# A change to a kernel

A Trainium2 kernel in raw Bass. Each change is traced through the code before it is run; then its result is given, and at the end why.

## The inputs

From the reference program:

~~~python
D_MODEL = 1024
BATCH = 1
SEQ = 512
DEPTH = 2
N_EVEN = (DEPTH + 1) // 2
N_ODD = DEPTH // 2
EPS = 1e-6
NEG_INF = -1e30
Q_BLOCK = 128
FOX_WIDTH = D_MODEL // 2
FOX_HEAD_DIM = 64
FOX_HEADS = FOX_WIDTH // FOX_HEAD_DIM
SC_WIDTH = D_MODEL - FOX_WIDTH
SC_GROUPS = SC_WIDTH // 64
SC_K = 3
AB_IN = 3 * FOX_WIDTH + FOX_HEADS + 3 * SC_WIDTH
LRU_WIDTH = D_MODEL
LRU_BW = 256
LRU_BLOCKS = LRU_WIDTH // LRU_BW
RG_CONV_K = 4
RG_C = 8.0
RG_MIN_RAD = 0.9
RG_MAX_RAD = 0.999
MEM_LEN = 256
MEM_HEADS = 4
MEM_HEAD_DIM = D_MODEL // MEM_HEADS
D_FF = ((8 * D_MODEL // 3 + 255) // 256) * 256
D_MIX = D_MODEL
POOL_WIDTH = D_MIX // 4
POOL_WINDOWS = (2, 4, 8, 16)
POOL_GROUP_DIM = POOL_WIDTH // len(POOL_WINDOWS)
NSA_WIDTH = D_MIX - POOL_WIDTH
N_Q_HEADS = 8
HEAD_DIM = NSA_WIDTH // N_Q_HEADS
N_KV_GROUPS = 2
HEADS_PER_GROUP = N_Q_HEADS // N_KV_GROUPS
KV_WIDTH = N_KV_GROUPS * HEAD_DIM
N_BRANCHES = 3
CMP_STRIDE = 16
CMP_BLOCK = 2 * CMP_STRIDE
SLC_BLOCK = 64
WINDOW = 512
def setup_inputs(seed=0):
    out = dict(first_inputs(seed))
    for name, value in second_inputs(seed + 1).items():
        if name != "x":
            out[name + "_2"] = value
    return out
def setup_inputs(seed=0):
    import zlib
    import numpy as np
    out = dict(_drawn_inputs(seed))
    spreads = {}
    factors = {'g_mix_post': 2.668,
     'g_cross_pre': 3.039,
     'g_cross_post': 2.722,
     'g_ffn_pre': 2.776,
     'g_ffn_post': 3.911,
     'c_conv_b': 3.164,
     'c_b_a': 39.359,
     'c_b_i': 8.0,
     'pool_scale_2': 22.623,
     'cmp_pos_k_2': 90.331,
     'cmp_k_w1_2': 2.841,
     'cmp_k_w2_2': 2.874,
     'cmp_pos_v_2': 33.072,
     'ln1_b_2': 3.445,
     'b_gate_2': 2.855}
    for name, (base, spread) in spreads.items():
        noise = np.random.default_rng([zlib.crc32(name.encode()), seed]).standard_normal(out[name].shape)
        drawn = base * np.exp(spread * noise) if base else spread * noise
        out[name] = jnp.asarray(drawn.astype(out[name].dtype))
    for name, factor in factors.items():
        out[name] = (out[name] * factor).astype(out[name].dtype)
    return out
~~~

## The kernel

This version passes the check below. Parts that the changes do not touch are left out, as marked.

~~~python
from contextlib import ExitStack
import numpy as np
import concourse.bass as bass
from concourse import mybir
F32 = mybir.dt.float32
F32R = mybir.dt.float32r
BF16 = mybir.dt.bfloat16
ALU = mybir.AluOpType
ACT = mybir.ActivationFunctionType
AX = mybir.AxisListType
S = 512
D = 1024
NT = 4
# ... lines 14 to 22 left out
NSTG = 3
NWR = 3
USZ = 2048
# ... lines 26 to 54 left out
    def __init__(self, sem, by=1):
        self.sem, self.by, self.n, self.points, self.known = sem, by, 0, {}, False
    def up(self, *point):
        self.n += self.by
        self.name(*point)
        return self.by
# ... lines 61 to 65 left out
    def at(self, *point):
        return self.sem, self.points[point] if self.known else self.by
# ... lines 68 to 74 left out
    def wait_ge(self, sem, value):
        if self.met.get(sem.name, 0) < value:
            self.met[sem.name] = value
            self.e.wait_ge(sem, value)
# ... lines 79 to 91 left out
        for k0 in range(0, nk, 2):
# ... lines 93 to 97 left out
        for k0 in range(0, 8, 2):
# ... lines 99 to 123 left out
        for k0 in (0, 4):
# ... lines 125 to 134 left out
    for k0 in (0, 4):
# ... lines 136 to 139 left out
    for k0 in (4, 6, 0, 2):
# ... lines 141 to 157 left out
def build(nc, T, out):
    with ExitStack() as ctx:
# ... lines 160 to 165 left out
        STG = sb("STG", [128, NSTG, USZ])
        WR = sb("WR", [128, NWR, 2, USZ], F32R)
# ... lines 168 to 185 left out
        P = ctx.enter_context(nc.psum_tensor("P", [128, 8, 512], F32))
# ... lines 187 to 191 left out
        mm, ac, ve = counter("matmul_done"), counter("scalar_done"), counter("vector_done")
# ... lines 193 to 200 left out
        U = {u[0]: n for n, u in enumerate(units)}
        nsplit = [0, 0]
        H4 = lambda z, k: HT[:, z, k, :]
        tbank = lambda s, t, half: 4 + 2 * (t % 2) + half if s in ("fox", "lru") else 2 * t + half
        ybank = lambda t: P[:, 2 * t:2 * t + 2, :]
        tcol = lambda t: slice(t * 128, (t + 1) * 128)
# ... lines 207 to 211 left out
        F_QA = BIG[:, 0:4096].rearrange("p (h n) -> p h n", h=8)
        F_KA = BIG[:, 4096:8192].rearrange("p (h n) -> p h n", h=8)
# ... lines 214 to 220 left out
        X_Q = BIG[:, 0:4096].rearrange("p (k n) -> p k n", k=NK)
        X_K = BIG[:, 4096:6144].rearrange("p (k n) -> p k n", k=NK)
# ... lines 223 to 233 left out
        N_QP = BIG[:, 0:4096].rearrange("p (h n) -> p h n", h=8)
        N_KP = BIG[:, 4096:6144].rearrange("p (z g n) -> p z g n", z=2, g=2)
# ... lines 236 to 254 left out
        down_units = lambda s, nk: [(s, "d", k0) for k0 in ((4, 6, 0, 2) if s == "fox" else range(0, nk, 2))]
        rms = {"start": (False, True, 2), "fox": (True, True, 4), "x0": (True, True, 2), "f0": (True, True, 2),
               "lru": (True, True, 4), "x1": (True, True, 2), "f1": (True, False, 2)}
# ... lines 258 to 264 stand in the diff
        def earlier(s, t, n=1):
            p = ORDER[s[0]].index(t) - n
            return ORDER[s[0]][p] if p >= 0 else None
        def fox_items():
            return [dict(t=t, heads=hs, kext=128 * (t + 1), diag=128 * t, first=hs[0] == 0, last=hs[-1] == 7, obanks=(t % 2,),
                         qk=[[(F_QA[:, h, tcol(t)], F_KA[:, h, 0:128 * (t + 1)])] for h in hs],
# ... lines 271 to 274 left out
        def cross_items():
            return [dict(t=t, heads=(h,), kext=256, diag=None, first=h == 0, last=h == 3,
                         obanks=(O_BANK[t % 2], O_BANK[t % 2] + 1),
                         qk=[[(X_Q[:, 2 * h + j, tcol(t)], X_K[:, 2 * h + j, :]) for j in range(2)]],
# ... lines 279 to 281 left out
        def nsa_items():
            return [dict(t=t, br=br, heads=hs, kext=128 * (t + 1), diag=128 * t, first=hs[0] == 0, last=hs[-1] == 7,
                         obanks=(N_OB(br), N_OB(br) + 1),
                         qk=[[(N_QP[:, h, tcol(t)], N_KP[:, br, h // 4, 0:128 * (t + 1)])] for h in hs],
                         sum=[STAT[:, 16 + 16 * (t % 2) + 8 * br + h:17 + 16 * (t % 2) + 8 * br + h] for h in hs],
                         o=[P[:, N_OB(br) + h // 4, (h % 4) * 96:(h % 4) * 96 + 96] for h in hs],
                         v=[[N_V[:, br, j, (h // 4) * 96:(h // 4) * 96 + 96] for j in range(t + 1)] for h in hs])
                    for t in ORDER["n"] for br in range(2)
                    for hs in (heads_of(t, h0) for h0 in range(0, 8, len(heads_of(t, 0))))]
# ... lines 291 to 296 stand in the diff
            items = items_of[s]()
            n = len(items)
# ... lines 299 to 310 left out
        def same_heads(items, i):
# ... lines 312 to 318 stand in the diff
            sp.dma_start(CST[:, :], T["consts"]).then_inc(consts_in.sem, consts_in.up("consts"))
            def tiles(*ts):
                for t in ts:
                    sp.dma_start(X[:, t, :], T["x"][0, tcol(t), :]).then_inc(x_in[t].sem, x_in[t].up("x"))
            tiles(0, 1)
            for n, (_, srcs, p, k, w) in enumerate(units):
                if n == 2:
                    tiles(2, 3)
                if n >= NSTG:
                    g.wait_ge(*ac.at("hi", n - NSTG))
                    g.wait_ge(*ve.at("lo", n - NSTG))
                dst = STG[0:p, n % NSTG, 0:k * w].rearrange("p (z k n) -> p z k n", z=len(srcs), k=k // len(srcs))
                for z, src in enumerate(srcs):
                    sp.dma_start(dst[:, z], src).then_inc(landed[n % NSTG].sem, landed[n % NSTG].up())
                landed[n % NSTG].name("unit", n)
            for t in range(NT):
                g.wait_ge(*ve.at("f5", "x", t))
                sp.dma_start(out[0, tcol(t), :], X[:, t, :]).then_inc(stored.sem, stored.up())
# ... lines 337 to 399 left out
        def tensor(pe):
# ... lines 401 to 403 left out
            def room(b, *until):
                for count, point in held[b]:
                    g.wait_ge(*count.at(*point))
                held[b] = list(until)
                return b
            def pick(banks, *until):
                n = turns.get(banks, 0)
                turns[banks] = n + 1
                return room(banks[n % len(banks)], *until)
            ALL = (0, 1, 2, 3, 4, 5, 6, 7)
            def mm3(o, lh, ll, rh, rl, first, last):
                pe.matmul(o, lh, rh, start=first, stop=False)
                pe.matmul(o, lh, rl, start=False, stop=False)
                return pe.matmul(o, ll, rh, start=False, stop=last)
            def tr(o, i, n=128):
                return pe.transpose(o, i, IDENT[0:n, 0:n])
            def take(name):
                n = U[name]
                _, _, _, k, w = units[n]
                g.wait_ge(*ve.at("lo", n))
                return [WR[:, n % NWR, z, 0:k * w].rearrange("p (k n) -> p k n", k=k) for z in range(2)]
# ... lines 425 to 431 left out
            def turn(s, t):
                g.wait_ge(*ve.at(s, "xn" if s in rms and rms[s][1] else "x", t))
                src = turn_src(s, t)
                for half in range(2):
                    b = room(tbank(s, t, half), (ve, (s, "lo", t, half)))
                    for j in range(4):
                        k = 4 * half + j
                        last = tr(P[:, b, j * 128:(j + 1) * 128], src[:, k * 128:(k + 1) * 128])
                    last.then_inc(mm.sem, mm.up(s, "T", t, half))
            def first_feats(blocks, prev):
# ... lines 442 to 448 left out
                for part in ([(i, 0, 256) for i in range(halves)], [(i, 256, 512) for i in range(halves)] +
                             [(i, 0, 512) for i in range(halves, 4)]):
                    for i, lo, hi in part:
                        name, c, point, reader = blocks[i]
                        if hi == 256:
                            for t in turn_at.get(i, ()):
                                turn(prev, t)
                            g.wait_ge(*ve.at(prev, "lo", 1, 1))
                        else:
# ... lines 458 to 460 left out
                            g.wait_ge(*ve.at(prev, "lo", 3, 1))
                        w = take(name)
                        b = room(i, reader) if lo == 0 else i
                        for k in range(NK):
                            last = mm3(P[:, b, lo:hi], w[0][:, k, c:c + 128], w[1][:, k, c:c + 128],
                                       HT[:, 0, k, lo:hi], HT[:, 1, k, lo:hi], k == 0, k == NK - 1)
                        last.then_inc(mm.sem, mm.up(*(point if hi == 512 else ("half", *point))))
# ... lines 468 to 502 stand in the diff
            ht_operand = lambda k: (H4(0, k), H4(1, k))
# ... lines 504 to 515 stand in the diff
                        last.then_inc(mm.sem, mm.up(s, "O", t, j0))
                for i, a, b_, c_, ends in att_steps(s):
                    if hook:
# ... lines 519 to 533 left out
                    if b_:
                        j0 = i - 2
                        b = pick(tbank, (ve if turned_by_vector(b_, j0) else ac, (s, "tc", j0)))
                        where[s, "t", j0] = b
                        g.wait_ge(*ac.at(s, "e", j0))
                        for j in range(len(b_["heads"]) * b_["kext"] // 128):
                            last = tr(P[:, b, j * 128:(j + 1) * 128], PB[j0 % NP][:, j * 128:(j + 1) * 128])
                        last.then_inc(mm.sem, mm.up(s, "t", j0))
                    if c_:
                        j0 = i - 3
# ... lines 544 to 547 left out
                        g.wait_ge(*(ve if turned_by_vector(c_, j0) else ac).at(s, "tc", j0))
                        nj = c_["kext"] // 128
                        for n, o in enumerate(c_["o"]):
                            for j in range(nj):
                                c = (n * nj + j) * 128
                                last = pe.matmul(o, PTB[j0 % NP][:, c:c + 128], c_["v"][n][j], start=j == 0, stop=j == nj - 1)
                        last.then_inc(mm.sem, mm.up(s, "o", j0))
# ... lines 555 to 561 stand in the diff
                    for half in range(2):
                        b = pick(ALL, (ve, ("mem", l, "lo", t, half)))
# ... lines 564 to 572 left out
            def fox():
# ... lines 574 to 614 left out
                    last.then_inc(mm.sem, mm.up("fox", "v", k0))
                    drop(("fox", "v", k0))
                memory_turn(0)
                for c in range(4):
                    w = take(("fox", "qk", c))
                    for j in range(2):
                        i = 4 * j + c
                        b = where["fox", "qk", i] = pick(ALL, (ac, ("fox", "qk", i)), (ve, ("fox", "qk", i)))
                        feat([z[:, NK * j:NK * j + NK] for z in w], 0, 128, b, ("fox", "qk", i))
                    drop(("fox", "qk", c))
# ... lines 625 to 631 stand in the diff
                g.wait_ge(*ve.at("mem", l, "lo", 1, 1))
# ... lines 633 to 653 left out
                g.wait_ge(*ve.at(prev, "lo", 3, 1))
                turns[ALL] = 4
                for c in range(4):
                    w = take((s, "q", c))
                    for j in range(2):
                        i = 2 * c + j
                        b = where[s, "q", i] = pick(ALL, (ac, (s, "q", i)))
# ... lines 661 to 667 stand in the diff
                    if i == 0:
# ... lines 669 to 702 left out
            def nsa(l, prev):
# ... lines 704 to 730 left out
                def second(z):
                    b = where[s, "second", z] = pick(ALL, (ve, (s, "second", z)))
                    g.wait_ge(*ve.at(s, "gh", z))
                    if z == 0:
                        last = pe.matmul(P[0:96, b, 0:62], W2[:, 2 * l, :], N_GH, start=True, stop=True)
                    else:
                        for gg in range(2):
                            last = pe.matmul(P[0:31, b, gg * 96:(gg + 1) * 96], N_GH[:, gg * 31:(gg + 1) * 31], W2[:, 2 * l + 1, :],
                                             start=True, stop=True)
                    last.then_inc(mm.sem, mm.up(s, "second", z))
# ... lines 741 to 757 left out
                head("k", 0, 0, "k", ve)
# ... lines 759 to 767 stand in the diff
                    for k in range(NK):
# ... lines 769 to 778 left out
                def scores(t):
                    b = where[s, "cs", t] = pick((2, 3), (ve, (s, "s8", t)))
                    g.wait_ge(*ve.at(s, "second", 1))
                    g.wait_ge(*ac.at(s, "q", 5))
                    for h in range(8):
                        gg = h // 4
                        last = pe.matmul(P[:, b, h * 31:(h + 1) * 31], N_Q[:, h, tcol(t)], N_KCMP[:, gg * 31:(gg + 1) * 31],
                                         start=True, stop=True)
                    last.then_inc(mm.sem, mm.up(s, "cs", t))
                def cmp_turn(t):
                    for q in range(2):
                        b = where[s, "ct", t, q] = pick((4, 5), (ac, (s, "cpt", t, q)))
                        g.wait_ge(*ve.at(s, "p8", t))
                        for hh in range(4):
                            last = tr(P[0:31, b, hh * 128:(hh + 1) * 128], N_S8[:, 4 * q + hh, :])
                        last.then_inc(mm.sem, mm.up(s, "ct", t, q))
                def cmp_out(t):
                    room(0, (ve, (s, "co", t)))
                    room(1, (ve, (s, "co", t)))
                    g.wait_ge(*ac.at(s, "cpt", t, 1))
                    for h in range(8):
                        last = pe.matmul(P[:, h // 4, (h % 4) * 96:(h % 4) * 96 + 96],
                                         N_CPT[:, h // 4, (h % 4) * 128:(h % 4 + 1) * 128], N_VCMP[:, h // 4, :],
                                         start=True, stop=True)
                    last.then_inc(mm.sem, mm.up(s, "co", t))
                def hook(i):
                    for part, t in nsa_hook(i):
                        if part == "scores":
                            scores(t)
                        if part == "turn":
# ... lines 809 to 819 stand in the diff
# ... lines 820 to 850 left out
        for l in range(2):
            for i in range(2):
                for half in range(2):
                    rows = slice(64 * half, 64 * half + 64)
# ... lines 855 to 869 stand in the diff
# ... lines 870 to 875 left out
            def turn(s, t):
                for half in range(2):
                    ks = slice(4 * half, 4 * half + 4)
# ... lines 879 to 885 stand in the diff
                    if post:
# ... lines 887 to 892 left out
                        if between and s not in ("fox", "lru"):
# ... lines 894 to 899 stand in the diff
# ... lines 900 to 917 left out
            def down(s, nk, prepare=None, plain=False):
                names = down_units(s, nk)
                for i in range(len(names) - 2):
# ... lines 921 to 923 left out
# ... lines 924 to 937 stand in the diff
# ... lines 938 to 940 left out
                        if s == "fox" and j == 2:
                            g.wait_ge(*ve.at("fox", "ybs", 2))
                        a.copy(PTB[j % NP][:, 0:kx], P[:, where[s, "t", j], 0:kx]).then_inc(ac.sem, ac.up(s, "tc", j))
# ... lines 944 to 954 left out
                    for it in ends:
# ... lines 956 to 958 left out
                        for j0 in range(0, nk, 4):
                            m = min(4, nk - j0)
# ... lines 961 to 966 stand in the diff
# ... lines 967 to 991 left out
            def fox():
# ... lines 993 to 1009 left out
                        a.copy(F_C[j], P[:, where["fox", "c", i], :]).then_inc(ac.sem, ac.up("fox", "c", i))
# ... lines 1011 to 1028 left out
                for c in range(4):
                    for i in (c, 4 + c):
                        dst = (F_QA, F_KA)[i // 4][0:64, 2 * (i % 4), :]
                        g.wait_ge(*mm.at("fox", "qk", i))
                        ps = P[0:64, where["fox", "qk", i], :]
                        if i < 4:
                            g.wait_ge(*ve.at("fox", "cum"))
                            g.wait_ge(*cum_in.at("k"))
                            a.mul(dst, ps, 0.125).then_inc(ac.sem, ac.up("fox", "qk", i))
                        else:
                            g.wait_ge(*ve.at("fox", "yb", 3))
# ... lines 1040 to 1054 stand in the diff
                for c in range(4):
                    for j in range(2):
                        i = 2 * c + j
                        g.wait_ge(*mm.at(s, "k", i))
                        a.copy(X_K[:, i, :], P[:, where[s, "k", i], 0:MEM_L]).then_inc(ac.sem, ac.up(s, "k", i))
# ... lines 1060 to 1063 left out
                for c in range(4):
                    for j in range(2):
                        i = 2 * c + j
                        g.wait_ge(*mm.at(s, "q", i))
# ... lines 1068 to 1074 stand in the diff
                turn(prev, 2)
                turn(prev, 3)
                after(down_units(prev, 8 if prev[0] in "xn" else 22)[-1])
                def prepare(k):
# ... lines 1079 to 1081 left out
                    if k >= 12:
                        g.wait_ge(*mm.at(s, "group", (k - 8) // 2 * 2))
                    elif k >= 4:
                        g.wait_ge(*mm.at(s, "u", 21))
                    a.copy(slot(k), ACTS[:, k, :]).then_inc(ac.sem, ac.up(s, "slot", k))
# ... lines 1087 to 1104 left out
            def lru():
# ... lines 1106 to 1149 left out
                def gelu(n):
                    for j in range(2):
                        i = 2 * n + j
                        g.wait_ge(*mm.at("lru", "g", i))
                        g.wait_ge(*ve.at("lru", "e2", i))
                        fn(L_GE[:, i % 4, :], P[:, where["lru", "g", i], :], ACT.Gelu_apprx_tanh, "lru", "g", i)
                def result(i):
                    g.wait_ge(*ve.at("lru", "y", i))
                    g.wait_ge(*mm.at("lru", "g", 7))
                    a.copy(H4(0, i), L_Y[:, i, :]).then_inc(ac.sem, ac.up("lru", "ys", i))
# ... lines 1160 to 1175 left out
                after(("lru", "ai", 1))
# ... lines 1177 to 1184 stand in the diff
                after(("lru", "ai", 3))
# ... lines 1186 to 1197 left out
            def nsa(l, prev):
# ... lines 1199 to 1203 left out
                def head(name, i, whole, part, point, by=None):
# ... lines 1205 to 1207 left out
                    if by:
                        a.mul(whole, ps[0:96, :], by).then_inc(ac.sem, ac.up())
                        a.mul(part[j:j + 32, :], ps[96:128, :], by).then_inc(ac.sem, ac.up(s, point, i))
# ... lines 1211 to 1220 left out
                def gelu(z):
                    g.wait_ge(*ve.at(prev, "x", 3))
                    g.wait_ge(*mm.at(s, "cmp", z, 16))
                    fn(N_GT[z], P[0:62, where[s, "cmp", z], 0:96], ACT.Gelu_apprx_tanh, s, "gh", z)
# ... lines 1225 to 1243 left out
                for i in range(2):
                    g.wait_ge(*mm.at(s, "p", i))
                    g.wait_ge(*ve.at(s, "bv", 1))
                    a.copy(N_U[:, i, 16:528], P[:, where[s, "p", i], :]).then_inc(ac.sem, ac.up(s, "pu", i))
# ... lines 1248 to 1259 left out
                def scores(t):
                    g.wait_ge(*ve.at(s, "s8m", t))
                    fn(N_S8, N_S8, ACT.Exp, s, "e8", t)
                def cmp_turn(t):
                    for q in range(2):
                        g.wait_ge(*mm.at(s, "ct", t, q))
                        if earlier(s, t) is not None:
                            g.wait_ge(*mm.at(s, "co", earlier(s, t)))
# ... lines 1268 to 1283 stand in the diff
            cross(0)
# ... lines 1285 to 1292 left out
            nsa(1, "f4")
# ... lines 1294 to 1308 stand in the diff
                if op1 is None:
# ... lines 1310 to 1320 left out
            def turn(s, t):
                for half in range(2):
                    ks = slice(4 * half, 4 * half + 4)
                    ps = P[:, tbank(s, t, half), :].rearrange("p (j n) -> p j n", j=4)
                    g.wait_ge(*ac.at(s, "hi", t, half))
                    rest(HT[:, 1, ks, tcol(t)], ps, HT[:, 0, ks, tcol(t)], s, "lo", t, half)
            def scaled(s, t):
# ... lines 1328 to 1334 stand in the diff
                        xn = norm_buf[t % n]
# ... lines 1336 to 1344 left out
                        if turned is not None:
# ... lines 1346 to 1351 stand in the diff
                col = lambda i: STAT[:, 4 * i + t:4 * i + t + 1]
                z = XN[:, t % 2, :]
                g.wait_ge(*mm.at(s, "y", t))
                if t >= 2:
                    g.wait_ge(*ac.at(s, "sq", t - 2))
                    g.wait_ge(*ve.at(s, "xg", t - 2))
                v.scalar_tensor_tensor(
                    out=z.rearrange("p (a n) -> p a n", a=2), in0=X[:, t, :].rearrange("p (a n) -> p a n", a=2), scalar=ALPHA,
                    in1=ybank(t), op0=ALU.mult, op1=ALU.add, accum_out=col(0)).then_inc(ve.sem, ve.up(s, "yfree", t))
# ... lines 1361 to 1373 left out
            def down(s, nk, prepare=None, plain=False):
                names = down_units(s, nk)
                for i in range(len(names) - 2):
                    if prepare:
                        for k in (2 * i + 6, 2 * i + 7):
                            prepare(k)
# ... lines 1380 to 1389 stand in the diff
                        hook(i)
                    if it:
                        h, nh, kx = it["heads"][0], len(it["heads"]), it["kext"]
                        g.wait_ge(*mm.at(s, "s", i))
                        if same_heads(items, i) is not None:
                            g.wait_ge(*ac.at(s, "e", same_heads(items, i)))
# ... lines 1396 to 1398 left out
                    if b_ and turned_by_vector(b_, i - 2):
                        j = i - 2
                        kx = len(b_["heads"]) * b_["kext"]
# ... lines 1402 to 1407 stand in the diff
                    for it in ends:
# ... lines 1409 to 1411 left out
                        for j0 in range(0, nk, 4):
                            m = min(4, nk - j0)
                            ps = P[:, where[s, "O", t, j0], 0:m * 128].rearrange("p (j n) -> p j n", j=m)
# ... lines 1415 to 1420 stand in the diff
                    ts(BC[:, t, :], BC[:, t, :], STAT[:, 88 + t:89 + t], None, ALU.mult, None, "mem", l, t)
            def memory_turn(l):
                for t in range(2):
                    for half in range(2):
                        for j in range(4):
                            k = 4 * half + j
                            hi_, lo_ = MT[:, 0, k, tcol(t)], MT[:, 1, k, tcol(t)]
                            g.wait_ge(*ac.at("mem", l, "hi", t, 4 * half + 3))
# ... lines 1429 to 1459 left out
            def fox():
# ... lines 1461 to 1497 left out
                g.wait_ge(*ve.now())
# ... lines 1499 to 1508 stand in the diff
                    for i in (c, 4 + c):
                        dst = (F_QA, F_KA)[i // 4][0:64, 2 * (i % 4) + 1, :]
                        g.wait_ge(*mm.at("fox", "qk", i))
                        ps = P[64:128, where["fox", "qk", i], :]
                        if i < 4:
                            g.wait_ge(*ve.at("fox", "cum"))
                            g.wait_ge(*cum_in.at("k"))
                            ts(dst, ps, 0.125, None, ALU.mult, None, "fox", "qk", i)
                        else:
# ... lines 1518 to 1526 stand in the diff
                        rest(H4(1, 4 + j), F_YB[j], H4(0, 4 + j), "fox", "ybs", j)
                def finish(it, j):
# ... lines 1529 to 1535 left out
                        g.wait_ge(*mm.at("fox", "O", earlier("fox", t, 2), 0))
# ... lines 1537 to 1543 stand in the diff
                for c in range(4):
# ... lines 1545 to 1554 left out
                def finish(it, j):
# ... lines 1556 to 1564 left out
                    tt(X_ON[:, t % 2, :].rearrange("p (b h d) -> p b h d", b=2, h=2),
# ... lines 1566 to 1572 stand in the diff
                turn(prev, 2)
                turn(prev, 3)
# ... lines 1575 to 1680 left out
            def nsa(l, prev):
# ... lines 1682 to 1704 left out
                def second(z):
                    b = where[s, "second", z]
                    g.wait_ge(*mm.at(s, "second", z))
                    if z == 0:
                        cp(N_KCMP, P[0:96, b, 0:62], s, "second", 0)
                    else:
                        cp(N_VCMP, P[0:31, b, 0:192].rearrange("p (g n) -> p g n", g=2), s, "second", 1)
# ... lines 1712 to 1754 left out
                    ve.name(s, "pooled", i)
# ... lines 1756 to 1764 stand in the diff
                    g.wait_ge(*mm.at(s, "v", t))
                    tt(GT[:, t, :], P[:, b, 384:408], BG[:, l, :], ALU.add, s, "gt", t)
                    cp(N_V[:, :, t, :], P[:, b, 0:384].rearrange("p (z n) -> p z n", z=2), s, "v", t)
                for i in range(2):
                    g.wait_ge(*ac.at(s, "yp", i))
# ... lines 1770 to 1776 left out
                def scores(t):
# ... lines 1778 to 1781 left out
                    else:
                        g.wait_ge(*mm.at(s, "pool", 1))
                        g.wait_ge(*ve.at(s, "yp", 1))
# ... lines 1785 to 1802 left out
                def cmp_out(t):
                    g.wait_ge(*mm.at(s, "co", t))
                    g.wait_ge(*ve.at(s, "w", t))
                    if earlier(s, t, 2) is not None:
                        g.wait_ge(*mm.at(s, "O", earlier(s, t, 2), 4))
                    tt(ov4(N_ON[:, t % 2, :]), ov(0), wv(m8), ALU.mult, s, "co", t)
                def finish(it, j):
# ... lines 1810 to 1819 left out
                    tt(ov4(N_TMP), ov(N_OB(br)), wv(w8), ALU.mult, s, "on", j)
# ... lines 1821 to 1837 stand in the diff
# ... lines 1838 to 1891 left out
~~~

## The check

Each version is built for the chip and then run in the instruction-level simulator with its race detector on. The run must end, and the outputs must be finite and agree with the reference within bounds. A version can fail by a data race, a semaphore race, a deadlock, NaN or inf, wrong values, a read of memory that it has not written, or a refusal by the build. The simulator fills memory that was never written with NaN and refuses most reads of bytes that still belong to an earlier tile. The race detector takes semaphore waits and drains, with what follows from them, as order. Queue order serves between TensorE's matmuls and transposes, except in the row-tile case below; on another engine it does not order a compute instruction's write after an earlier compute instruction's read, whatever the distance. It also counts as data races, when nothing orders them, two engines on one PSUM bank and 32-partition quadrant, reads included; two matmuls from different row tiles of one tiling mode into one bank and quadrant; and two Pool instructions in which different Q7 cores both read or both write the same 16 partitions, the cores being counted from each operand's start partition. A wait on an engine's compute instruction covers its earlier compute instructions. Most reads of SBUF or PSUM bytes last written under another tensor's name are refused, padding included.

## Change 1, to the kernel above

~~~diff
--- before.py
+++ after.py
@@ -258,7 +258,12 @@
         norm_buf = [XN[:, 0, :], XN[:, 1, :], BIG[:, 9216:10240], BIG[:, 10240:11264]]
         turn_src = lambda s, t: norm_buf[t % rms[s][2]] if s in rms and rms[s][1] else X[:, t, :]
         O_BANK = [0, 6]
-        FOX_YBS = {1: 2, 2: 3, 5: 0, 6: 1}
+        FOX_YBS = {3: 2, 4: 3, 5: 0, 6: 1}
+        SPLITS = {"f": {7: (("qk", 2), 0), 8: (("qk", 2), 1), 9: (("qk", 2), 2), 11: (("qk", 2), 3), 12: (("qk", 3), 0),
+                        13: (("qk", 3), 1), 14: (("qk", 3), 2), 15: (("qk", 3), 3)},
+                  "x": {3: (("q", 3), 0), 4: (("q", 3), 1), 5: (("q", 3), 2), 7: (("q", 3), 3)},
+                  "n": {9: (("v", 0), 0), 10: (("v", 0), 1), 11: (("v", 0), 2), 12: (("v", 0), 3), 27: (("v", 4), 0),
+                        28: (("v", 4), 1), 29: (("v", 4), 2), 30: (("v", 4), 3)}}
         N_OB = lambda br: O_BANK[1 - br]
         ORDER = {"f": (3, 2, 1, 0), "n": (3, 2, 1, 0), "x": (0, 1, 2, 3)}
         heads_of = lambda t, h0: range(h0, h0 + (4, 2, 1, 1)[t])
@@ -291,6 +296,7 @@
         items_of = {"fox": fox_items, "x0": cross_items, "x1": cross_items, "n0": nsa_items, "n1": nsa_items}
         s_banks = {"f": (2, 3, 4), "x": (2, 3), "n": (2, 3)}
         t_banks = {"f": (5, 6, 7), "x": (4, 5), "n": (4, 5)}
+        last_banks = {"f": (1,), "x": (6, 7), "n": (0, 1)}
         on_parts = {"f": (0, 4, F_ON), "x": (0, 8, X_ON), "n": (2, 6, N_ON)}
         where = {}
         def att_steps(s):
@@ -312,7 +318,7 @@
             return next((j for j in range(i - 1, -1, -1) if set(items[j]["heads"]) & set(items[i]["heads"])), None)
         turned_by_vector = lambda it, j: len(it["heads"]) == 4 or j % 2 == 1
         def nsa_hook(i):
-            parts = {"norm": (1, 8, 24, 38), "turn": (3, 16, 32, 40), "out": (5, 20, 36, 44), "scores": (None, 7, 23, 37)}
+            parts = {"scores": (2, 9, 23, 37), "norm": (3, 10, 24, 38), "turn": (5, 16, 32, 40), "out": (7, 20, 36, 44)}
             return [(part, ORDER["n"][at.index(i)]) for part, at in parts.items() if i in at]
         def sync(sp):
             g = Gate(sp)
@@ -468,35 +474,39 @@
                         where[point] = i
                         if hi == 512 and (i == 3 or blocks[i + 1][0] != name):
                             drop(name)
+            def out_groups(s, nk):
+                rows_of = [name[2] for name in down_units(s, nk)]
+                return [[k] for k in rows_of[:-2]] + [rows_of[-2:]]
+            def out_tile(s, nk, operand, points, t, n, plain=False):
+                groups = out_groups(s, nk)
+                if n == 0:
+                    free = (ve, (s, "yfree", t)) if s in rms else (ac, (s, "sq", t))
+                    room(2 * t, free)
+                    room(2 * t + 1, free)
+                for k0 in groups[n]:
+                    if k0 == nk - 2 and t >= 2 and not plain and s != "f5":
+                        turn(s, t - 2)
+                    w = take((s, "d", k0))
+                    for j in range(2):
+                        k = k0 + j
+                        g.wait_ge(*points(k, t))
+                        lh, ll = operand(k)
+                        for half in range(2):
+                            c = slice(half * 512, half * 512 + 512)
+                            last = mm3(P[:, 2 * t + half, :], lh[:, tcol(t)], ll[:, tcol(t)], w[0][:, j, c],
+                                       w[1][:, j, c], k == groups[0][0], k == groups[-1][-1] + 1)
+                return last
             def out_proj(s, nk, operand, points, first=range(NT), plain=False):
-                names = down_units(s, nk)
-                rows_of = [name[2] for name in names]
-                groups = [[k] for k in rows_of[:-2]] + [rows_of[-2:]]
-                for group in groups:
-                    last_group = len(group) == 2
-                    for t in first if group[0] == groups[0][0] else range(NT):
+                groups = out_groups(s, nk)
+                for n, group in enumerate(groups):
+                    for t in first if n == 0 else range(NT):
                         if callable(t):
                             t()
                             continue
-                        if group[0] == groups[0][0]:
-                            free = (ve, (s, "yfree", t)) if s in rms else (ac, (s, "sq", t))
-                            room(2 * t, free)
-                            room(2 * t + 1, free)
-                        for k0 in group:
-                            if k0 == nk - 2 and t >= 2 and not plain and s != "f5":
-                                turn(s, t - 2)
-                            w = take((s, "d", k0))
-                            for j in range(2):
-                                k = k0 + j
-                                g.wait_ge(*points(k, t))
-                                lh, ll = operand(k)
-                                for half in range(2):
-                                    c = slice(half * 512, half * 512 + 512)
-                                    last = mm3(P[:, 2 * t + half, :], lh[:, tcol(t)], ll[:, tcol(t)], w[0][:, j, c],
-                                               w[1][:, j, c], k == groups[0][0], k == groups[-1][-1] + 1)
-                        if last_group:
+                        last = out_tile(s, nk, operand, points, t, n, plain)
+                        if n == len(groups) - 1:
                             last.then_inc(mm.sem, mm.up(s, "y", t))
-                    if not last_group:
+                    if n < len(groups) - 1:
                         last.then_inc(mm.sem, mm.up(s, "group", group[0]))
                     for k0 in group:
                         drop((s, "d", k0))
@@ -504,12 +514,12 @@
             def attend(s, need, values, hook=None):
                 sbank, tbank = s_banks[s[0]], t_banks[s[0]]
                 items = items_of[s]()
-                def turn_result(t):
+                def turn_result(t, banks=None):
                     k0, nk, on = on_parts[s[0]]
                     g.wait_ge(*ve.at(s, "on", "x", t))
                     for j0 in range(0, nk, 4):
                         m = min(4, nk - j0)
-                        b = pick(tbank, (ve, (s, "olo", t, j0)))
+                        b = room(banks[j0 // 4], (ve, (s, "olo", t, j0))) if banks else pick(tbank, (ve, (s, "olo", t, j0)))
                         where[s, "O", t, j0] = b
                         for j in range(m):
                             last = tr(P[:, b, j * 128:(j + 1) * 128], on[:, t % 2, (j0 + j) * 128:(j0 + j + 1) * 128])
@@ -555,7 +565,7 @@
                     for it in ends:
                         if i < len(items) + 2 and not (s[0] == "n" and not it["br"]):
                             turn_result(it["t"])
-                return lambda: turn_result(items[-1]["t"])
+                return lambda: turn_result(items[-1]["t"], last_banks[s[0]])
             def memory_turn(l):
                 for t in range(2):
                     g.wait_ge(*ve.at("mem", l, t))
@@ -625,7 +635,7 @@
                 g.wait_ge(*cum_in.at("q"))
                 last_turn = attend("fox", lambda h: (ve if h % 2 else ac).at("fox", "qk", 4 + h // 2), ve.at("fox", "v", 3))
                 out_proj("fox", 8, ht_operand, lambda k, t: ve.at("fox", "ybs", k - 4) if k >= 4 else ve.at("fox", "olo", t, 0),
-                         [1, 2, last_turn, 3, 0], plain=True)
+                         [1, last_turn, 2, 3, 0], plain=True)
             def cross(l):
                 s, prev = f"x{l}", ("fox", "lru")[l]
                 turns[ALL] = 0
@@ -661,7 +671,7 @@
                         feat(w, 128 * j, 128, b, (s, "q", i))
                     drop((s, "q", c))
                 last_turn = attend(s, lambda h: ac.at(s, "q", 2 * h + 1), ve.at(s, "v", 3))
-                out_proj(s, 8, ht_operand, lambda k, t: ve.at(s, "olo", t, k // 4 * 4), [1, 0, last_turn, 2, 3])
+                out_proj(s, 8, ht_operand, lambda k, t: ve.at(s, "olo", t, k // 4 * 4), [1, last_turn, 0, 2, 3])
             def ffn(s, prev):
                 slot = lambda k: (RB4[:, 0, k, :], RB4[:, 1, k, :]) if k < 4 else (H4(0, (k - 4) % NK), H4(1, (k - 4) % NK))
                 for i in range(11):
@@ -759,9 +769,9 @@
                 hidden_turn(1)
                 head("k", 0, 1, "k", ve)
                 drop((s, "k", 0))
-                second(1)
                 head("k", 1, 0, "k", ve)
                 drop((s, "k", 1))
+                second(1)
                 ws = [take((s, "v", 0)), take((s, "v", 4))]
                 for t in range(NT):
                     b = where[s, "v", t] = pick(ALL, (ve, (s, "v", t)))
@@ -809,11 +819,12 @@
                             cmp_turn(t)
                         if part == "out":
                             cmp_out(t)
-                scores(ORDER["n"][0])
+                    if i == len(nsa_items()) + 1:
+                        out_tile(s, 8, ht_operand, points, 3, 0)
+                points = lambda k, t: ve.at(s, "yp", 1) if k < 2 else ve.at(s, "olo", t, 0 if k < 6 else 4)
                 g.wait_ge(*pw_zero.at("zeros", s))
                 last_turn = attend(s, lambda h: ve.at(s, "k", 2), ve.at(s, "v", 3), hook)
-                out_proj(s, 8, ht_operand, lambda k, t: ve.at(s, "yp", 1) if k < 2 else ve.at(s, "olo", t, 0 if k < 6 else 4),
-                         [1, 3, last_turn, 2, 0])
+                out_proj(s, 8, ht_operand, points, [1, last_turn, 2, 0])
             start()
             fox()
             cross(0)
@@ -855,15 +866,21 @@
                     pool_w.append((PW[rows, l, i, 64 * half:64 * half + 64], T["pool_w_2"][l, 2 * i + half]))
         def scalar(a):
             g = Gate(a)
-            def hi(n):
+            def hi(n, part=0, of=1):
                 _, _, p, k, w = units[n]
                 g.wait_ge(*landed[n % NSTG].at("unit", n))
                 if n >= NWR:
                     g.wait_ge(*mm.at("w", n - NWR))
-                a.copy(WR[0:p, n % NWR, 0, 0:k * w], STG[0:p, n % NSTG, 0:k * w]).then_inc(ac.sem, ac.up("hi", n))
-            def after(name):
+                cut = slice(part * k * w // of, (part + 1) * k * w // of)
+                a.copy(WR[0:p, n % NWR, 0, cut], STG[0:p, n % NSTG, cut]).then_inc(
+                    ac.sem, ac.up("hi", n, *((part,) if part < of - 1 else ())))
+            def after(name, part=0, of=1):
                 if U[name] + 3 < len(units):
-                    hi(U[name] + 3)
+                    hi(U[name] + 3, part, of)
+            def split_part(s, i):
+                if i in SPLITS[s[0]]:
+                    name, part = SPLITS[s[0]][i]
+                    after((s, *name), part, 4)
             def fn(o, i, f, *point, **kw):
                 a.activation(o, i, f, **kw).then_inc(ac.sem, ac.up(*point))
             def rstd(c, t, junk, src, *point):
@@ -879,7 +896,7 @@
                     g.wait_ge(*mm.at(s, "T", t, half))
                     ps = P[:, tbank(s, t, half), :].rearrange("p (j n) -> p j n", j=4)
                     a.copy(HT[:, 0, ks, tcol(t)], ps).then_inc(ac.sem, ac.up(s, "hi", t, half))
-            def norm_tile(s, t, between=None, turned=None):
+            def norm_tile(s, t, between=None, turned=None, middle=None):
                 if s in rms:
                     post, pre, n = rms[s]
                     xn = norm_buf[t % n]
@@ -894,6 +911,8 @@
                             between()
                         if turned is not None:
                             turn(s, turned)
+                    if middle:
+                        middle()
                     if pre:
                         if post:
                             g.wait_ge(*ve.at(s, "x", t))
@@ -924,14 +943,11 @@
                     after(names[i])
                 for t in range(NT):
                     norm_tile(s, t, (lambda: after(names[-2])) if t == NT - 1 else None,
-                              t - 1 if t in (1, 2) and not plain and s != "f5" else None)
-                if plain:
-                    after(names[-1])
-            def attend(s, hook=None):
+                              t - 1 if t in (1, 2) and not plain and s != "f5" else None,
+                              (lambda: after(names[-1])) if plain and t == NT - 1 else None)
+            def attend(s, tail=None):
                 items = items_of[s]()
                 for i, it, b_, c_, ends in att_steps(s):
-                    if hook:
-                        hook(i)
                     if b_ and not turned_by_vector(b_, i - 2):
                         j = i - 2
                         kx = len(b_["heads"]) * b_["kext"]
@@ -961,6 +977,9 @@
                             g.wait_ge(*mm.at(s, "O", t, j0))
                             ps = P[:, where[s, "O", t, j0], 0:m * 128].rearrange("p (j n) -> p j n", j=m)
                             a.copy(HT[:, 0, k0 + j0:k0 + j0 + m, tcol(t)], ps).then_inc(ac.sem, ac.up(s, "ohi", t, j0))
+                    split_part(s, i)
+                    if tail:
+                        tail(i)
             def memory_stats(l, junk):
                 for t in range(2):
                     g.wait_ge(*mem_in.at(l))
@@ -1040,15 +1059,13 @@
                             a.copy(dst, ps).then_inc(ac.sem, ac.up("fox", "qk", i))
                     if c < 2:
                         after(("fox", "qk", c))
-                def hook(i):
-                    if i in (4, 8):
-                        after(("fox", "qk", 2 if i == 4 else 3))
+                def tail(i):
                     if i in FOX_YBS:
                         j = FOX_YBS[i]
                         g.wait_ge(*mm.at("fox", "qk", 7))
                         g.wait_ge(*ve.at("fox", "yb", j))
                         a.copy(H4(0, 4 + j), F_YB[j]).then_inc(ac.sem, ac.up("fox", "ybs", j))
-                attend("fox", hook)
+                attend("fox", tail)
                 down("fox", 8, plain=True)
             def cross(l):
                 s, prev = f"x{l}", ("fox", "lru")[l]
@@ -1068,7 +1085,7 @@
                         a.mul(X_Q[:, i, :], P[:, where[s, "q", i], :], MEM_D ** -0.5).then_inc(ac.sem, ac.up(s, "q", i))
                     if c < 3:
                         after((s, "q", c))
-                attend(s, lambda i: after((s, "q", 3)) if i == 5 else None)
+                attend(s)
                 down(s, 8)
             def ffn(s, prev):
                 slot = lambda k: RB4[:, 0, k, :] if k < 4 else H4(0, (k - 4) % NK)
@@ -1177,8 +1194,8 @@
                 decay(0)
                 after(("lru", "g", 0))
                 gates(2)
+                gelu(0)
                 after(("lru", "ai", 2))
-                gelu(0)
                 gelu(1)
                 after(("lru", "g", 1))
                 gates(3)
@@ -1268,16 +1285,13 @@
                         else:
                             g.wait_ge(*mm.at(s, "pool", 1))
                         a.copy(N_CPT[:, q, :], P[0:31, where[s, "ct", t, q], :]).then_inc(ac.sem, ac.up(s, "cpt", t, q))
-                def hook(i):
-                    if i in (12, 20):
-                        after((s, "v", 0 if i == 12 else 4))
+                def tail(i):
                     for part, t in nsa_hook(i):
                         if part == "scores":
                             scores(t)
                         if part == "turn":
                             cmp_turn(t)
-                scores(ORDER["n"][0])
-                attend(s, hook)
+                attend(s, tail)
                 down(s, 8)
             start()
             fox()
@@ -1294,15 +1308,19 @@
             ffn("f5", "n1")
         def vector(v):
             g = Gate(v)
-            def lo(n):
+            def lo(n, part=0, of=1):
                 _, _, p, k, w = units[n]
-                g.wait_ge(*ac.at("hi", n))
-                cut = slice(0, k * w)
+                g.wait_ge(*ac.at("hi", n, *((part,) if part < of - 1 else ())))
+                cut = slice(part * k * w // of, (part + 1) * k * w // of)
                 v.tensor_tensor(WR[0:p, n % NWR, 1, cut], STG[0:p, n % NSTG, cut], WR[0:p, n % NWR, 0, cut].bitcast(F32),
-                                ALU.subtract).then_inc(ve.sem, ve.up("lo", n))
-            def after(name):
+                                ALU.subtract).then_inc(ve.sem, ve.up("lo", n, *((part,) if part < of - 1 else ())))
+            def after(name, part=0, of=1):
                 if U[name] + 3 < len(units):
-                    lo(U[name] + 3)
+                    lo(U[name] + 3, part, of)
+            def split_part(s, i):
+                if i in SPLITS[s[0]]:
+                    name, part = SPLITS[s[0]][i]
+                    after((s, *name), part, 4)
             def tt(o, x, y, op, *point):
                 v.tensor_tensor(o, x, y, op).then_inc(ve.sem, ve.up(*point))
             def ts(o, x, s1, s2, op0, op1, *point):
@@ -1328,7 +1346,7 @@
                 g.wait_ge(*ac.at(s, "rp", t))
                 g.wait_ge(*bc[1].at(s))
                 stt(norm_buf[t % rms[s][2]], X[:, t, :], STAT[:, 8 + t:9 + t], BC[:, 1, :], ALU.mult, ALU.mult, s, "xn", t)
-            def norm_tile(s, t, between=None, turned=None):
+            def norm_tile(s, t, between=None, turned=None, middle=None):
                 if s in rms:
                     post, pre, n = rms[s]
                     if post:
@@ -1346,6 +1364,8 @@
                             turn(s, turned)
                         if between and s not in ("fox", "lru"):
                             between()
+                    if middle:
+                        middle()
                     if pre:
                         scaled(s, t)
                     return
@@ -1380,10 +1400,9 @@
                     after(names[i])
                 for t in range(NT):
                     norm_tile(s, t, (lambda: after(names[-2])) if t == NT - 1 else None,
-                              t - 1 if t in (1, 2) and not plain and s != "f5" else None)
-                if plain:
-                    after(names[-1])
-            def attend(s, finish, hook=None):
+                              t - 1 if t in (1, 2) and not plain and s != "f5" else None,
+                              (lambda: after(names[-1])) if plain and t == NT - 1 else None)
+            def attend(s, finish, hook=None, tail=None):
                 items = items_of[s]()
                 for i, it, b_, c_, ends in att_steps(s):
                     if hook:
@@ -1402,6 +1421,8 @@
                         g.wait_ge(*mm.at(s, "t", j))
                         if j >= NP:
                             g.wait_ge(*mm.at(s, "o", j - NP))
+                        if s == "fox" and j == 3:
+                            g.wait_ge(*ve.at("fox", "ybs", 3))
                         cp(PTB[j % NP][:, 0:kx], P[:, where[s, "t", j], 0:kx], s, "tc", j)
                     if c_ and c_["last"]:
                         finish(c_, i - 3)
@@ -1415,6 +1436,9 @@
                             ks = slice(k0 + j0, k0 + j0 + m)
                             g.wait_ge(*ac.at(s, "ohi", t, j0))
                             rest(HT[:, 1, ks, tcol(t)], ps, HT[:, 0, ks, tcol(t)], s, "olo", t, j0)
+                    split_part(s, i)
+                    if tail:
+                        tail(i)
             def memory_stats(l):
                 for t in range(2):
                     g.wait_ge(*ac.at("mem", l, t))
@@ -1499,10 +1523,10 @@
                 ts(n8, c8, -1.0, None, ALU.mult, None, "fox", "neg_cum")
                 cp(CUM[:, :], c8, "fox", "cum")
                 memory_stats(0)
-                after(("fox", "v", 0))
                 for t in range(NT):
                     g.wait_ge(*mm.at("fox", "v", 4))
                     cp(F_V[:, t, :], P[:, where["fox", "v", t], :], "fox", "v", t)
+                after(("fox", "v", 0))
                 after(("fox", "v", 4))
                 memory_turn(0)
                 for c in range(4):
@@ -1518,9 +1542,7 @@
                             cp(dst, ps, "fox", "qk", i)
                     if c < 2:
                         after(("fox", "qk", c))
-                def hook(i):
-                    if i in (4, 8):
-                        after(("fox", "qk", 2 if i == 4 else 3))
+                def tail(i):
                     if i in FOX_YBS:
                         j = FOX_YBS[i]
                         g.wait_ge(*ac.at("fox", "ybs", j))
@@ -1537,7 +1559,7 @@
                     tt(F_ON[:, t % 2, :].rearrange("p (h d) -> p h d", h=8), P[:, t % 2, :].rearrange("p (h d) -> p h d", h=8),
                        rs.unsqueeze(2).broadcast_to([128, 8, 64]), ALU.mult, "fox", "on", j)
                     ve.name("fox", "on", "x", t)
-                attend("fox", finish, hook)
+                attend("fox", finish, tail=tail)
                 down("fox", 8, plain=True)
             def cross(l):
                 s, prev = f"x{l}", ("fox", "lru")[l]
@@ -1566,7 +1588,7 @@
                        P[:, b0:b0 + 2, :].rearrange("p b (h d) -> p b h d", h=2),
                        rs.rearrange("p (b h) -> p b h", b=2).unsqueeze(3).broadcast_to([128, 2, 2, 256]), ALU.mult, s, "on", j)
                     ve.name(s, "on", "x", t)
-                attend(s, finish, lambda i: after((s, "q", 3)) if i == 5 else None)
+                attend(s, finish)
                 down(s, 8)
             def ffn(s, prev, scale):
                 slot = lambda z, k: RB4[:, z, k, :] if k < 4 else H4(z, (k - 4) % NK)
@@ -1756,9 +1778,9 @@
                 key(0)
                 hidden(1)
                 key(1)
-                second(1)
                 after((s, "k", 0))
                 key(2)
+                second(1)
                 after((s, "k", 1))
                 for t in range(NT):
                     b = where[s, "v", t]
@@ -1821,17 +1843,16 @@
                     g.wait_ge(*ve.now())
                     tt(N_ON[:, t % 2, :], N_ON[:, t % 2, :], N_TMP, ALU.add, *((s, "on", "x", t) if br else ()))
                 def hook(i):
-                    if i in (12, 20):
-                        after((s, "v", 0 if i == 12 else 4))
+                    for part, t in nsa_hook(i):
+                        if part == "out":
+                            cmp_out(t)
+                def tail(i):
                     for part, t in nsa_hook(i):
                         if part == "scores":
                             scores(t)
                         if part == "norm":
                             cmp_norm(t)
-                        if part == "out":
-                            cmp_out(t)
-                scores(ORDER["n"][0])
-                attend(s, finish, hook)
+                attend(s, finish, hook, tail)
                 down(s, 8)
             start()
             fox()
~~~

### Trace

1. Hunks, in order.
- Tables: `FOX_YBS` moves items 2 and 3 to steps 3 and 4; `SPLITS` cuts conversions into quarters (STG, WR); `last_banks` names PSUM banks.
- `nsa_hook`: scores (2, 9, 23, 37), norm (3, 10, ...), turn (5, 16, 32, 40), out (7, 20, ...).
- Tensor: `out_groups`/`out_tile` factored out; the last `turn_result` takes fixed banks; orders `[1, last_turn, ...]`; `second(1)` after the second key head; NSA tile 3 group 0 is issued in the hook at step len+1, banks 6, 7.
- Scalar: `hi` and `after` take parts; `middle` in `norm_tile`; `hook` at step start becomes `tail` at step end for fox and nsa; lru `gelu(0)` is moved before `after(("lru","ai",2))`.
- Vector: `lo` parts, `middle`, a PTB wait at j == 3, tails, `after(("fox","v",0))` later, `second(1)` later; `cmp_out` stays in the hook.

2. Split conversions. With k*w = 2048 and of = 4, the cuts are 0:512, 512:1024, 1024:1536, 1536:2048. Scalar names parts 0 to 2 `("hi", n, part)` and the last `("hi", n)`; vector waits on the same names. Sync waits for `ac.at("hi", n - NSTG)` and `ve.at("lo", n - NSTG)`, both the final part. `hi` waits for `mm.at("w", n - NWR)`, the unit named in SPLITS, which the tensor queue drops before `attend` (q 3, v 0, v 4, qk 2, qk 3). Every name has parts 0 to 3 exactly once. The naming closes this.

3. FOX_YBS. Do late reads of F_YB[2] and F_YB[3] meet PTB writes? Item j is turned at step j+2. Scalar copies j = 2 at step 4 after `ve.at("fox","ybs",2)`; vector issues that in tail(3), after scalar's tail(3). Vector copies j = 3 at step 5 and now waits for `ybs 3`, issued in tail(4), whose own wait on `ac.at("fox","ybs",3)` covers scalar's read. Both waits are reachable. The exact aliases lie in omitted lines.

4. Last turn banks. Fox uses bank 1: t = 0 output sits in bank 0, and `room(1, ...)` waits for whatever bank 1 holds. Tile 1 uses banks 2, 3, so starting it first is harmless; tile 0 claims bank 1 after the turn and waits for `olo`. Cross uses 6, 7, claimed again only by tile 3. NSA uses 0, 1, and tile 0 comes last. `room` waits on `held[b]` every time.

5. Early NSA tile. There are 16 + 16 + 8 + 4 = 44 items, so it runs at step 45 in banks 6, 7. The last user there is br = 0, item 41, output at step 44; item 42 at step 45 uses bank 0. `take((s,"d",0))` needs the unit made by `after((s,"k",1))`, issued before attention. `points(0, 3)` is `yp 1`. No cycle in sight.

6. NSA hook against tail, first trip. Tensor step 5: `hook(5)` runs `cmp_turn(3)`, two picks over banks (4, 5), each held until `(ac, (s,"cpt",3,q))`. Then the turn of item 3 does `pick(tbank, ...)` over the same tuple (4, 5); the third pick returns to the first bank and waits for `cpt 3 0`. Scalar step 5: item 3 is odd, so vector turns it and scalar has no copy; of this step's work its exp of item 5 needs only scores and vector's first half of the step. It reaches tail(5) and writes `cpt`. This trip gets through.

7. Middle trip, step 16. Tensor: `hook(16)` runs `cmp_turn(2)`, leaving banks 4 and 5 held for `cpt 2 0` and `cpt 2 1`. Next in the same step, b_ is item 14: `b = pick(tbank, (... (s, "tc", j0)))`, and `room` does `g.wait_ge(*count.at(*point))` on a `cpt 2 q`. Only after that are the transposes issued and `mm.up(s, "t", 14)` attached.
Scalar: item 14 is t = 3, br = 1, one head, even index, so `turned_by_vector` is false. The first thing in scalar's step 16 is the copy `a.copy(PTB[j % NP][:, 0:kx], P[:, where[s, "t", j], 0:kx])`, which reads what `mm t 14` writes. Its wait stands in omitted lines 938-940, but the copy cannot be ordered after the transposes without it. `cmp_turn(2)`, which raises `cpt 2 0`, is now in `tail(16)`, after the copy.

8. Does anything break this circle? Before the change scalar ran `hook(i)` ahead of the copy, so cpt was written first; the diff removes exactly `if hook: hook(i)` there. Tensor's order has not moved: `if hook:` is still the first thing in its loop. Could the bank be another one? `t_banks["n"]` is (4, 5), and both banks are held by cpt, so the turns count makes no difference. Could another engine raise it? `cpt` is counted by `ac` only, and the counter value lies past tc 14's on that in-order queue. Vector takes no part. Tensor waits for scalar's cpt, scalar waits for tensor's t 14: a cycle on every schedule. Steps 32 (item 30) and 40 (item 38, two heads, even) repeat it.

9. Scores over (2, 3). At steps 2, 9, 23, 37 the tensor picks one bank, held by `ve s8`; the same step's scores take the other. The waiting pick falls in the next step, after vector's tail. Vector's tc at 9 needs `t 7`, which does not wait for s8. No second cycle. `cmp_norm` at 3 feeds the turn at 5; `cmp_out` at 7 is a hook on both tensor and vector and needs scalar's tail(5).

10. Other places. `second(1)` moves past key head 2 on both tensor and vector alike. Vector's later `after(("fox","v",0))` converts qk 1, not needed for `mm fox v 4`. `middle` at t = 3 waits for the drop of the last down unit, which the tensor issues right after its last output tile. The lru move depends on omitted vector lines, and its order stays open. If a race were hidden there or in the aliases of step 3, nothing printed shows it.

11. Weighing. The step 16 cycle is certain given printed code, save for the omitted but necessary wait before the copy. No race certain to come earlier was found. The forecast is a deadlock in the first NSA attention, tensor on `cpt` of tile 2 and scalar on the transposes of item 14.

Verdict before the run: it deadlocks (chance of passing: 5 in 100).

### Result

The version deadlocked.

~~~text
DeadlockException: Deadlock detected!
simulate(): machine quiescent with 57 timeline(s) still parked — deadlock:
  core 0 I-10206: parked on SemWait { wait: SyncWait { sync_type: semaphore, id: 101, ant_name: Some("scalar_done"), wait_mode: sem_ge_imm, wait_value: Some(895), wait_reg: None }, receive_overhead_ns: 29 }
  core 0 I-19524: parked on SemWait { wait: SyncWait { sync_type: semaphore, id: 100, ant_name: Some("matmul_done"), wait_mode: sem_ge_imm, wait_value: Some(646), wait_reg: None }, receive_overhead_ns: 8 }
~~~

## Trying a fix

Steps 7 and 8 found this fault: the tensor queue's wait for `scalar_done` 895 is likely `cpt`, scalar's for `matmul_done` 646 likely `t 14`. A repair must let scalar run `cmp_turn` before its PTB copy; a scalar `hook` does so at all four trips.

~~~diff
--- before.py
+++ after.py
@@ -946,7 +946,9 @@
                               t - 1 if t in (1, 2) and not plain and s != "f5" else None,
                               (lambda: after(names[-1])) if plain and t == NT - 1 else None)
-            def attend(s, tail=None):
+            def attend(s, tail=None, hook=None):
                 items = items_of[s]()
                 for i, it, b_, c_, ends in att_steps(s):
+                    if hook:
+                        hook(i)
                     if b_ and not turned_by_vector(b_, i - 2):
                         j = i - 2
@@ -1286,11 +1288,13 @@
                             g.wait_ge(*mm.at(s, "pool", 1))
                         a.copy(N_CPT[:, q, :], P[0:31, where[s, "ct", t, q], :]).then_inc(ac.sem, ac.up(s, "cpt", t, q))
+                def hook(i):
+                    for part, t in nsa_hook(i):
+                        if part == "turn":
+                            cmp_turn(t)
                 def tail(i):
                     for part, t in nsa_hook(i):
                         if part == "scores":
                             scores(t)
-                        if part == "turn":
-                            cmp_turn(t)
-                attend(s, tail)
+                attend(s, tail, hook)
                 down(s, 8)
             start()
~~~

Scalar now empties both `ct` banks before it waits for item 14's transposes, so the tensor's `pick` is released. The new wait needs `p8`, raised in earlier vector tails, and the previous tile's `co`, issued in earlier tensor hooks, so no printed circle remains. The early output tile at step 45 and the reordered lru conversions could still hide a second fault in left-out lines, which keeps some doubt. Chance of passing: 80 in 100.

The patched version passed the check.

The run confirms that raising `cpt` ahead of the PTB copy removes the deadlock, and no further fault appeared, though the patched version was not run on a chip. The patch cures the fault. It is not the only repair, as the "must" of the try has it: a tensor `cmp_turn` placed after the transposes of the same step would open this circle as well (not run). It gives up only the move of scalar's `cmp_turn` to the step's end; `scores` and the other tails stay. The quarter conversions and early output tile passed only with the rest, so no hunk is proven alone.

## Why change 1 failed

The deciding rule comes from the code: `room` makes the next user of a bank wait for its release, so that release must not be queued behind an operation that needs the bank's next use. Before the change, scalar's `if hook:` ran `cmp_turn` ahead of the copy. A chip would hang too: the Trainium skill's PSUM page calls ScalarE's queue strict FIFO, and its page on debugging hangs lists unsatisfiable semaphore waits as a cause (not run).

The trace in hindsight. The forecast was right. Steps 7 and 8 decided it, after step 6 had shown why the first turn, at step 5, gets through: item 3 is odd and vector copies it. The recount holds: 16 + 16 + 8 + 4 = 44 items, item 14 at step 16, and items 30 and 38 also even at steps 32 and 40. Step 1 has one slip that does not touch the forecast: `second(1)` followed the second key head before the change, and now follows the third, `head("k", 1, 0, "k", ve)`, as step 10 has it.

Step 3's buffer aliases, step 6's exp conditions, step 7's copy wait and step 10's lru order rest on omitted lines. The patched version passes with the quarter conversions, fixed last banks, early output tile and lru move unchanged, so those doubts are settled for the check.

To carry over. When the release of a bank or buffer moves later in an engine's queue, check whether the producer takes the same bank or buffer again for work that this engine, directly or through another engine, must wait for before the moved release. Test a trip for each engine that can do the copy, since here the odd items escape and the even ones close the cycle.
